# Rescheduling of the statistic, normalisation and rope steps in the three per-engine attention issue orders

A Trainium2 kernel in raw Bass, reviewed for correctness before it was run.

## The reference

~~~python
import math
import jax, jax.numpy as jnp
from jax import lax
import numpy as np
D_MODEL = 1024
BATCH = 1
SEQ = 512
DEPTH = 2
DEC_BATCH = 1
DEC_SEQ = 512
PAST_LEN = 128
DIFF_HEADS = 4
DIFF_DH = 64
DIFF_DV = 2 * DIFF_DH
DIFF_WIDTH = DIFF_HEADS * DIFF_DV
MLA_HEADS = 4
MLA_NOPE = 128
MLA_ROPE = 64
MLA_V = 128
Q_LORA = 256
KV_LORA = 128
MLA_WIDTH = MLA_HEADS * MLA_V
MIX_WIDTH = DIFF_WIDTH + MLA_WIDTH
IN_COLS = 3 * DIFF_WIDTH + Q_LORA + KV_LORA + MLA_ROPE
D_FF = ((8 * D_MODEL + 3 * 256 - 1) // (3 * 256)) * 256
ROPE_THETA = 10000.0
Q_BLOCK = 128
EPS = 1e-6
kernel_name = "hybrid_diffattn_mla_encoder"
def _rms(x, g):
    xf = x.astype(jnp.float32)
    y = xf * lax.rsqrt(jnp.mean(xf * xf, axis=-1, keepdims=True) + EPS)
    return (y * g.astype(jnp.float32)).astype(x.dtype)
def _rope(x, pos):
    d = x.shape[-1]
    half = d // 2
    inv = 1.0 / (ROPE_THETA ** (jnp.arange(half, dtype=jnp.float32) * 2.0 / d))
    ang = pos.astype(jnp.float32)[:, None] * inv[None, :]
    cos = jnp.cos(ang)[None, :, None, :]
    sin = jnp.sin(ang)[None, :, None, :]
    xf = x.astype(jnp.float32)
    x1, x2 = xf[..., :half], xf[..., half:]
    out = jnp.concatenate([x1 * cos - x2 * sin, x2 * cos + x1 * sin], axis=-1)
    return out.astype(x.dtype)
def _to_blocks(t):
    b, s = t.shape[:2]
    return t.reshape((b, s // Q_BLOCK, Q_BLOCK) + t.shape[2:]).swapaxes(0, 1)
def _from_blocks(t):
    nb, b, qb = t.shape[:3]
    return t.swapaxes(0, 1).reshape((b, nb * qb) + t.shape[3:])
def _diff_attention(q, k, v, lam, subln_g, lam_init):
    b, s = q.shape[:2]
    q = q.reshape(b, s, DIFF_HEADS, 2, DIFF_DH)
    k = k.reshape(b, s, DIFF_HEADS, 2, DIFF_DH)
    scale = DIFF_DH ** -0.5
    def blk(qb):
        sc = jnp.einsum('bqhcd,bkhcd->bhcqk', qb, k).astype(jnp.float32) * scale
        p = jax.nn.softmax(sc, axis=-1)
        a = p[:, :, 0] - lam * p[:, :, 1]
        return jnp.einsum('bhqk,bkhe->bqhe', a.astype(v.dtype), v)
    o = _from_blocks(lax.map(blk, _to_blocks(q)))
    o = _rms(o, subln_g) * (1.0 - lam_init)
    return o.reshape(b, s, DIFF_WIDTH)
def _mla_attention(q_nope, q_pe, k_nope, k_pe, v):
    b, s = q_nope.shape[:2]
    scale = (MLA_NOPE + MLA_ROPE) ** -0.5
    def blk(qs):
        qn, qp = qs
        sc = (jnp.einsum('bqhd,bkhd->bhqk', qn, k_nope)
              + jnp.einsum('bqhr,bkr->bhqk', qp, k_pe)).astype(jnp.float32) * scale
        p = jax.nn.softmax(sc, axis=-1)
        return jnp.einsum('bhqk,bkhd->bqhd', p.astype(v.dtype), v)
    o = _from_blocks(lax.map(blk, (_to_blocks(q_nope), _to_blocks(q_pe))))
    return o.reshape(b, s, MLA_WIDTH)
def _layer(x, pos, l, attn_norm, w_in, lam_q1, lam_k1, lam_q2, lam_k2, diff_subln,
           q_a_norm, w_q_b, kv_a_norm, w_kv_b, w_o, ffn_norm, w_gate, w_up, w_down):
    b, s, _ = x.shape
    h = _rms(x, attn_norm[l])
    z = h @ w_in[l]
    o1 = DIFF_WIDTH
    o2 = o1 + DIFF_WIDTH
    o3 = o2 + DIFF_WIDTH
    o4 = o3 + Q_LORA
    o5 = o4 + KV_LORA
    dq = _rope(z[..., :o1].reshape(b, s, 2 * DIFF_HEADS, DIFF_DH), pos)
    dk = _rope(z[..., o1:o2].reshape(b, s, 2 * DIFF_HEADS, DIFF_DH), pos)
    dv = z[..., o2:o3].reshape(b, s, DIFF_HEADS, DIFF_DV)
    c_q = z[..., o3:o4]
    c_kv = z[..., o4:o5]
    k_pe = z[..., o5:]
    lam_init = 0.8 - 0.6 * math.exp(-0.3 * l)
    lam = (jnp.exp(jnp.sum(lam_q1[l].astype(jnp.float32) * lam_k1[l].astype(jnp.float32)))
           - jnp.exp(jnp.sum(lam_q2[l].astype(jnp.float32) * lam_k2[l].astype(jnp.float32)))
           + lam_init)
    y_diff = _diff_attention(dq, dk, dv, lam, diff_subln[l], lam_init)
    qh = (_rms(c_q, q_a_norm[l]) @ w_q_b[l]).reshape(b, s, MLA_HEADS, MLA_NOPE + MLA_ROPE)
    q_nope = qh[..., :MLA_NOPE]
    q_pe = _rope(qh[..., MLA_NOPE:], pos)
    kvh = (_rms(c_kv, kv_a_norm[l]) @ w_kv_b[l]).reshape(b, s, MLA_HEADS, MLA_NOPE + MLA_V)
    k_nope = kvh[..., :MLA_NOPE]
    v = kvh[..., MLA_NOPE:]
    k_pe = _rope(k_pe[:, :, None, :], pos)[:, :, 0, :]
    y_mla = _mla_attention(q_nope, q_pe, k_nope, k_pe, v)
    x = x + jnp.concatenate([y_diff, y_mla], axis=-1) @ w_o[l]
    h = _rms(x, ffn_norm[l])
    x = x + (jax.nn.silu(h @ w_gate[l]) * (h @ w_up[l])) @ w_down[l]
    return x
def _trunk(x, attn_norm, w_in, lam_q1, lam_k1, lam_q2, lam_k2, diff_subln,
           q_a_norm, w_q_b, kv_a_norm, w_kv_b, w_o, ffn_norm, w_gate, w_up, w_down, final_norm):
    pos = jnp.arange(x.shape[1], dtype=jnp.int32)
    for l in range(DEPTH):
        x = _layer(x, pos, l, attn_norm, w_in, lam_q1, lam_k1, lam_q2, lam_k2, diff_subln,
                   q_a_norm, w_q_b, kv_a_norm, w_kv_b, w_o, ffn_norm, w_gate, w_up, w_down)
    return _rms(x, final_norm)
def setup_inputs(seed: int = 0) -> dict:
    key = jax.random.key(seed)
    ks = jax.random.split(key, 20)
    f32 = jnp.float32
    def w(k, shape, fan_in):
        return jax.random.normal(k, shape, f32) * (fan_in ** -0.5)
    def gain(k, shape):
        return 1.0 + 0.05 * jax.random.normal(k, shape, f32)
    return {
        "x_prompt": jax.random.normal(ks[0], (BATCH, SEQ, D_MODEL), f32),
        "x_sample": jax.random.normal(ks[1], (DEC_BATCH, DEC_SEQ, D_MODEL), f32),
        "attn_norm": gain(ks[2], (DEPTH, D_MODEL)),
        "w_in": w(ks[3], (DEPTH, D_MODEL, IN_COLS), D_MODEL),
        "lam_q1": 0.1 * jax.random.normal(ks[4], (DEPTH, DIFF_DH), f32),
        "lam_k1": 0.1 * jax.random.normal(ks[5], (DEPTH, DIFF_DH), f32),
        "lam_q2": 0.1 * jax.random.normal(ks[6], (DEPTH, DIFF_DH), f32),
        "lam_k2": 0.1 * jax.random.normal(ks[7], (DEPTH, DIFF_DH), f32),
        "diff_subln": gain(ks[8], (DEPTH, DIFF_DV)),
        "q_a_norm": gain(ks[9], (DEPTH, Q_LORA)),
        "w_q_b": w(ks[10], (DEPTH, Q_LORA, MLA_HEADS * (MLA_NOPE + MLA_ROPE)), Q_LORA),
        "kv_a_norm": gain(ks[11], (DEPTH, KV_LORA)),
        "w_kv_b": w(ks[12], (DEPTH, KV_LORA, MLA_HEADS * (MLA_NOPE + MLA_V)), KV_LORA),
        "w_o": w(ks[13], (DEPTH, MIX_WIDTH, D_MODEL), MIX_WIDTH),
        "ffn_norm": gain(ks[14], (DEPTH, D_MODEL)),
        "w_gate": w(ks[15], (DEPTH, D_MODEL, D_FF), D_MODEL),
        "w_up": w(ks[16], (DEPTH, D_MODEL, D_FF), D_MODEL),
        "w_down": w(ks[17], (DEPTH, D_FF, D_MODEL), D_FF),
        "final_norm": gain(ks[18], (D_MODEL,)),
    }
def reference(x_prompt, x_sample, attn_norm, w_in, lam_q1, lam_k1, lam_q2, lam_k2, diff_subln,
              q_a_norm, w_q_b, kv_a_norm, w_kv_b, w_o, ffn_norm, w_gate, w_up, w_down, final_norm):
    y_prompt = _trunk(x_prompt, attn_norm, w_in, lam_q1, lam_k1, lam_q2, lam_k2, diff_subln,
                      q_a_norm, w_q_b, kv_a_norm, w_kv_b, w_o, ffn_norm, w_gate, w_up, w_down, final_norm)
    y_sample = _trunk(x_sample, attn_norm, w_in, lam_q1, lam_k1, lam_q2, lam_k2, diff_subln,
                      q_a_norm, w_q_b, kv_a_norm, w_kv_b, w_o, ffn_norm, w_gate, w_up, w_down, final_norm)
    return (y_prompt, y_sample)
_drawn_inputs = setup_inputs
def setup_inputs(seed=0):
    import zlib
    import numpy as np
    out = dict(_drawn_inputs(seed))
    spreads = {}
    factors = {'q_a_norm': 8.0, 'kv_a_norm': 5.657}
    for name, (base, spread) in spreads.items():
        noise = np.random.default_rng([zlib.crc32(name.encode()), seed]).standard_normal(out[name].shape)
        drawn = base * np.exp(spread * noise) if base else spread * noise
        out[name] = __import__('jax').numpy.asarray(drawn.astype(out[name].dtype))
    for name, factor in factors.items():
        out[name] = (out[name] * factor).astype(out[name].dtype)
    return out
~~~

## The kernel before

This version passed the check below.

Parts that the change does not touch are left out, as marked.

~~~python
from contextlib import ExitStack
import math
import numpy as np
import concourse.bass as bass
from concourse import mybir
from concourse.alu_op_type import AluOpType as ALU
ACT = mybir.ActivationFunctionType
F32 = mybir.dt.float32
F32R = mybir.dt.float32r
I32 = mybir.dt.int32
AX_X = mybir.AxisListType.X
P = 128
D = 1024
KT = D // P
T = 512
NT = T // P
L = 2
B = 2
H = 4
DH = 64
ROPE = 64
NOPE = 128
QL = 256
KVL = 128
FF = 2816
FT = FF // P
FC = FT // 2
CH = 1024
EPS = 1e-6
DIFF_SCALE = DH ** -0.5
MLA_SCALE = (NOPE + ROPE) ** -0.5
LAM_INIT = [0.8 - 0.6 * math.exp(-0.3 * l) for l in range(L)]
SEED = 64
CHUNKS = ([f"dv{j}" for j in range(4)] + ["q0", "k0", "q1", "ckv", "k1", "q2", "k2", "q3", "k3"]
          + ["cq0", "cq1", "kpe", "pe", "kvb", "qn"] + [f"oa{j}" for j in range(4)] + [f"ob{j}" for j in range(4)])
NCH = len(CHUNKS)
FCH = 6
RAW = 3
WS_ATT = 3
WS_FFN = 6
assert NCH % RAW == 0 and NCH % WS_ATT == 0 and FCH % RAW == 0 and FCH % WS_FFN == 0
CHUNKS_LAYER = B * NCH + FC * FCH
UNITS = 2 * H * NT
PE_FILL = {
    0: ["Pa k1"], 1: ["Pb k1"], 2: ["Pa q2"], 3: ["Pb q2"], 4: ["Pa k2"], 5: ["Pb k2"],
    6: ["Pa q3"], 7: ["Pb q3"], 8: ["Pa k3"], 9: ["Pb k3"], 10: ["P cq0"], 11: ["P cq1"], 12: ["Pa kpe"], 13: ["Pb kpe"],
    14: ["P kn0"], 15: ["P pe0", "P qn0"], 16: ["P vm0", "P vm1"], 17: ["P vm2", "P vm3"], 18: ["P kn1", "P qn1"],
    20: ["P kn2", "P qn2"], 21: ["P oa0"], 23: ["P oa1"], 24: ["P kn3", "P qn3"],
    26: ["P oa2"], 27: ["P oa3"], 28: ["P oa4"], 29: ["P oa5"], 30: ["P oa6"],
}
PE_STAT = {1: "ST ckv", 6: "ST y0", 10: "ST y1", 13: "ST cq", 16: "ST y2", 18: "ST y3", 25: "ST n"}
PE_SPREAD = {2: "RB ckv", 7: "RB y0", 11: "RB y1", 14: "RB cq", 17: "RB y2", 19: "RB y3", 26: "RB n"}
ACT_REST = {
    0: ["RH q1"], 2: ["RH k1"], 3: ["SH ckv"], 4: ["RH q2"], 6: ["RH k2"], 8: ["RH q3", "SH y0"], 10: ["RH k3"],
    11: ["LC cq0"], 12: ["SH y1", "LC cq1"], 14: ["RH kpe", "PH kn0", "SH cq"], 15: ["RH pe0", "PH qn0"],
    16: ["RH pe1", "PH vm0", "PH vm1"], 17: ["PH vm2", "PH vm3"], 18: ["SH y2", "PH kn1", "PH qn1"],
    20: ["SH y3", "PH kn2", "PH qn2", "SQ 0", "SQ 1"], 21: ["SQ 2", "SQ 3"], 22: ["SQ 4", "SQ 5"], 23: ["SQ 6", "SQ 7"],
    24: ["PH kn3", "PH qn3"],
}
DVE_REST = {
    0: ["RP q1"], 1: ["RL q1", "RQ ckv"], 2: ["RP k1"], 3: ["AP ckv"], 4: ["AL ckv", "RP q2"], 5: ["RL q2"],
    6: ["RQ y0", "RP k2"], 8: ["AP y0", "RP q3"], 9: ["AL y0", "RL q3"], 10: ["RQ y1", "RP k3"],
    12: ["AP y1"], 13: ["AL y1", "RQ cq"], 14: ["RP kpe", "AP cq", "RL kpe", "PL kn0", "AL cq"],
    15: ["RP pe0", "PL qn0", "RL pe0"], 16: ["RP pe1", "RQ y2", "PL vm0", "PL vm1"], 17: ["RL pe1", "PL vm2", "PL vm3"],
    18: ["AP y2", "RQ y3"], 19: ["AL y2", "PL kn1", "PL qn1"], 20: ["AP y3"], 21: ["AL y3", "PL kn2", "PL qn2"],
    22: ["YL 4", "XO oa0"], 24: ["XO oa1"], 25: ["PL kn3", "PL qn3", "RQ n"], 26: ["YL 5"],
    27: ["XO oa2"], 28: ["XO oa3"], 29: ["XO oa4"], 30: ["YL 6", "XO oa5"], 31: ["XO oa6"],
}
DVE_FIRST = {3: ["RL k1"], 7: ["RL k2"], 11: ["RL k3"]}
def order(text):
    return [tuple(int(w) if w.isdigit() else w for w in item.split()) for item in text]
def tensor_order():
    o = ["V", "P q0", "P k0", "P q1", "P ckv"]
    for i in range(UNITS):
        if i == 16:
            o += ["T 15", "P pe1"]
        o.append(f"S {i}")
        if i in PE_STAT:
            o.append(PE_STAT[i])
        late = [f"A {(i - 3) // 2}"] if i % 2 and 1 < i < 16 else []
        if i == 16:
            o.append("A 7")
        elif i % 2 and i > 17:
            o.append(f"A {(i - 3) // 2}")
        o += PE_FILL.get(i, []) + late
        if i in PE_SPREAD:
            o.append(PE_SPREAD[i])
        if i not in (0, 16):
            o.append(f"T {i - 1}")
    return order(o + ["P oa7", "T 31", "Pa ob0", "A 15", "Pa ob1", "Pb ob0", "Pb ob1"] + [f"P ob{n}" for n in range(2, KT)])
def scalar_order():
    o = ["V", "RH q0", "RH k0", "LC ckv"]
    for i in range(UNITS):
        if i == 16:
            o += ["TH 15"]
        o.append(f"EX {i}")
        if i % 4 == 1 and i > 4:
            o.append(f"YC {i // 4 - 1}")
        if i not in (0, 16):
            o.append(f"TH {i - 1}")
        o += ACT_REST.get(i, [])
    return order(o + ["TH 31", "SN 0", "SN 1", "YC 7"] + [f"SN {k}" for k in range(2, KT)])
def vector_order():
    o = ["V", "RP q0", "RL q0", "RP k0", "RL k0"]
    for i in range(UNITS):
        if i == 16:
            o += ["TL 14", "CB 15", "TL 15"]
        if i > 1 and i not in (16, 17):
            o.append(f"TL {i - 2}")
        if i not in (0, 16):
            o.append(f"CB {i - 1}")
        o += DVE_FIRST.get(i, [])
        o.append(f"MX {i}")
        o += DVE_REST.get(i, [])
    o += ["CB 31", "TL 30", "XO oa7", "AN 0", "AN 1", "TL 31", "AN 2", "LN 0", "AN 3", "YL 7", "LN 1"]
    for n in range(KT):
        o.append(f"XO ob{n}")
        if n + 4 < KT:
            o.append(f"AN {n + 4}")
        if n + 2 < KT:
            o.append(f"LN {n + 2}")
    return order(o)
TENSOR_ORDER, SCALAR_ORDER, VECTOR_ORDER = tensor_order(), scalar_order(), vector_order()
STATS = [s[1] for s in TENSOR_ORDER if s[0] == "RB"]
NSTAT = len(STATS)
TILES = []
for _s in TENSOR_ORDER:
    if _s[0] in ("P", "Pa"):
        TILES.append(_s[1])
TILE = {n: i for i, n in enumerate(TILES)}
NTILE = len(TILES)
assert NTILE == 42 and NTILE % 2 == 0 and NSTAT == 7
def numbered(names):
    return {n: i for i, n in enumerate(names)}
DV_MM = 7
ROPED = numbered([s[1] for s in VECTOR_ORDER if s[0] == "RP"])
ROPE_SPLITS = numbered([(n, c) for n in ROPED for c in range(2 if n[0] in "qp" else 1)])
PLAIN = numbered(["dv0", "dv1", "dv2", "dv3"] + [s[1] for s in VECTOR_ORDER if s[0] == "PL"])
LATENT = numbered([s[1] for s in SCALAR_ORDER if s[0] == "LC"])
OUTS = numbered([s[1] for s in VECTOR_ORDER if s[0] == "XO"])
SQUARED = numbered([(f"y{s[1]}", 0) if s[0] == "YC" else ("ckv", 0) if s[1] == "ckv" else ("cq", int(s[1][2])) if s[0] == "LC"
                    else ("n", s[1]) for s in SCALAR_ORDER if s[0] in ("LC", "SQ") or s[0] == "YC" and s[1] < H])
SQUARES = {}
for _s in STATS:
    _n = {"n": KT, "cq": 2}.get(_s, 1)
    _at = sum(len(v) for v in SQUARES.values())
    SQUARES[_s] = list(range(_at, _at + _n))
NSQ = sum(len(v) for v in SQUARES.values())
NSQ_LAYER = B * NSQ + 2 * KT
NADD = KT
NADD_LAYER = B * NADD + 2 * KT
NSTAT_LAYER = B * NSTAT + 2
NEV = 2 * 16 + 16
RSQRT_LINKS = 12
def chunk_of(tile):
    if tile in ("pe0", "pe1"):
        return CHUNKS.index("pe")
    if tile[:2] == "qn":
        return CHUNKS.index("qn")
    if tile[:2] in ("kn", "vm"):
        return CHUNKS.index("kvb")
    if tile[0] == "o":
        return CHUNKS.index(tile[:2] + str(int(tile[2]) // 2))
    return CHUNKS.index(tile)
CHUNK_FREE = [0, 1, 2, 6] + [DV_MM + max(TILE[t] for t in TILES if chunk_of(t) == j) for j in range(4, NCH)]
NMM = DV_MM + NTILE
FMM = 8 + 2 * KT
FCHUNK_FREE = [2, 3, 6, 7, FMM - 1, FMM - 1]
PRE_LAM = 4
PRE_DVE = PRE_LAM + 4 * L
FINAL = KT + RSQRT_LINKS + 1 + KT
FINAL_ADD = [FINAL * b + KT for b in range(B)]
FINAL_DG = [FINAL * b + KT + RSQRT_LINKS + 1 for b in range(B)]
FINAL_T = [FINAL_DG[b] + k + 1 for b in range(B) for k in range(KT)]
FINAL_SQ = [FINAL * b + k - 1 if k >= 2 else FINAL_ADD[0] * b for b in range(B) for k in range(KT)]
def e_buffer(ev):
    return ev % 6 if ev < 32 else (ev + 2) % 6
def e_before(ev):
    unit = lambda x: x // 2 if x < 32 else x - 16
    old = [x for x in range(ev) if e_buffer(x) == e_buffer(ev)]
    return unit(old[-1]) if old else unit(max(x for x in range(NEV) if e_buffer(x) == e_buffer(ev))) - UNITS
class Count:
    def __init__(self, sem, half=0, step=0, layer=None, seed=SEED, before=0, unit=1):
        self.sem, self.half, self.step, self.seed, self.before, self.unit = sem, half, step, seed, before, unit
        self.layer = layer if layer is not None else B * half + FC * step
    def half_at(self, l, b, j):
        return l * (self.layer * self.unit) + b * (self.half * self.unit) + (self.seed + (self.before + j + 1) * self.unit)
    def step_at(self, l, c, j):
        at = self.before + B * self.half
        return l * (self.layer * self.unit) + c * (self.step * self.unit) + (self.seed + (at + j + 1) * self.unit)
    def layer_at(self, l, j):
        return l * (self.layer * self.unit) + (self.seed + (j + 1) * self.unit)
def encoder_trunk(nc, xT, watt, wffn, tables, gains, lam, out):
    with ExitStack() as ctx:
        KB = 1024
        cursor = [nc.sbuf_base + (-nc.sbuf_base) % 64]
        def region(size):
            at = cursor[0]
            cursor[0] += size
            return at
        def at(name, shape, offset, dt=F32):
            return nc.alloc_sbuf_tensor_at(name, shape, dt, offset=offset)
        def psum(name):
            return ctx.enter_context(nc.psum_tensor(name, [P, T], F32))
        r_x = region(32 * KB)
        r_h = region(32 * KB)
        r_yv = region(32 * KB)
        r_raw = region(RAW * 4 * KB)
        r_w = region(WS_ATT * 8 * KB)
        r_qk = region(24 * KB)
        r_at = region(16 * KB)
        r_e = region(8 * KB)
        r_ckv = region(4 * KB)
        r_s = region(16 * KB)
        r_c = region(4 * KB + 1024 + 256 * 5 )
        assert cursor[0] <= nc.sbuf_usable_end, (cursor[0], nc.sbuf_usable_end)
        x = at("x", [P, B, KT, T], r_x)
        h0 = [at(f"h0_{s}", [P, KT, T], r_h + i * 16 * KB, F32R) for i, s in enumerate(("hi", "lo"))]
        h1 = [at(f"h1_{s}", [P, KT, T], r_yv + i * 16 * KB, F32R) for i, s in enumerate(("hi", "lo"))]
        ydiff = [at(f"ydiff_{s}", [P, H, T], r_yv + i * 8 * KB, F32R) for i, s in enumerate(("hi", "lo"))]
        v = [at(f"v_{s}", [P, NT, H * P], r_yv + (16 + i * 8) * KB, F32R) for i, s in enumerate(("hi", "lo"))]
        raw = at("raw", [P, RAW, CH], r_raw)
        w = [[at(f"w_{s}{n}", [P, CH], r_w + (n * 8 + i * 4) * KB, F32R) for i, s in enumerate(("hi", "lo"))]
             for n in range(WS_FFN)]
        qd = [[[at(f"qd{n}{c}_{s}", [P, T], r_qk + (n * 12 + c * 4 + i * 2) * KB, F32R)
                for i, s in enumerate(("hi", "lo"))] for c in range(2)] for n in range(2)]
        kd = [[at(f"kd{n}_{s}", [P, T], r_qk + (n * 12 + 8 + i * 2) * KB, F32R)
               for i, s in enumerate(("hi", "lo"))] for n in range(2)]
        cq = [[at(f"cq{n}_{s}", [P, T], r_qk + (n * 4 + i * 2) * KB, F32R)
               for i, s in enumerate(("hi", "lo"))] for n in range(2)]
        kpe = [at(f"kpe_{s}", [P, T], r_qk + (8 + i * 2) * KB, F32R) for i, s in enumerate(("hi", "lo"))]
        ckv = [at(f"ckv_{s}", [P, T], r_ckv + i * 2 * KB, F32R) for i, s in enumerate(("hi", "lo"))]
        ymla = [[at(f"ymla{n}_{s}", [P, T], (r_qk + (12 + n * 4 + i * 2) * KB) if n < 3 else r_ckv + i * 2 * KB, F32R)
                 for i, s in enumerate(("hi", "lo"))] for n in range(H)]
        qpe = [at(f"qpe{n}", [P, T], r_h + n * 2 * KB, F32R) for n in range(H)]
        qn = [[at(f"qn{n}_{s}", [P, T], r_h + (16 + n * 4 + i * 2) * KB, F32R)
               for i, s in enumerate(("hi", "lo"))] for n in range(2)]
        kn = [[at(f"kn{n}_{s}", [P, T], r_h + (24 + n * 4 + i * 2) * KB, F32R)
               for i, s in enumerate(("hi", "lo"))] for n in range(2)]
        aT = [[at(f"aT{n}_{s}", [P, NT, 2 * P], r_at + (n * 8 + i * 4) * KB, F32R)
               for i, s in enumerate(("hi", "lo"))] for n in range(2)]
        u = [[[at(f"u{t}{b}_{s}", [P, T], r_at + (t * 8 + b * 4 + i * 2) * KB, F32R)
               for i, s in enumerate(("hi", "lo"))] for b in range(B)] for t in range(2)]
        h0_t = at("h0_t", [P, KT, T], r_h + 16 * KB)
        h1_t = at("h1_t", [P, KT, T], r_yv + 16 * KB)
        ydiff_t = at("ydiff_t", [P, H, T], r_yv + 8 * KB)
        cq_t = [at(f"cq_t{n}", [P, T], r_qk + (n * 4 + 2) * KB) for n in range(2)]
        ckv_t = at("ckv_t", [P, T], r_ckv + 2 * KB)
        e = [at(f"e{n}", [P, T], r_e + n * 2 * KB if n < 4 else r_s + n * 2 * KB) for n in range(6)]
        silu = [at(f"silu{n}", [P, T], r_e + n * 2 * KB) for n in range(2)]
        gated = [at(f"gated{n}", [P, T], r_e + (4 + n * 2) * KB) for n in range(2)]
        sq = [at(f"sq{n}", [P, T], r_s + n * 2 * KB) for n in range(2)]
        acc = at("acc", [P, T], r_s + 4 * KB)
        dg = at("dg", [P, NT, P], r_s + 6 * KB)
        r1 = at("r1", [P, T], r_s + 12 * KB)
        r2 = at("r2", [P, T], r_s + 14 * KB)
        cs = at("cs", [P, 2, T], r_c)
        small = [r_c + 4 * KB]
        def little(name, n, dt=F32):
            o = small[0]
            small[0] += -(-n * 4 // 32) * 32
            assert small[0] <= cursor[0], name
            return at(name, [P, n], o, dt)
        ident = little("ident", P)
        masks = little("masks", 4)
        ones = little("ones", P)
        g = little("g", 4 * L * KT + KT)
        gsmall = little("gsmall", L * 4)
        gsub = little("gsub", L)
        lamv = little("lamv", 2 * L)
        mx = little("mx", NEV)
        ls = little("ls", NEV)
        rc = little("rc", 4)
        ms = [little(f"ms{n}", NT) for n in range(3)]
        yi = little("yi", NT, I32)
        yy = little("yy", NT)
        zero = little("zero", 1)
        lamt = e[0]
        bank = [psum(f"bank{n}") for n in range(8)]
        tail = 7
        def sem(name):
            return ctx.enter_context(nc.semaphore(name))
        s_load = sem("constants_loaded")
        s_xload = [sem(f"x_loaded{b}") for b in range(B)]
        s_raw = [Count(sem(f"raw_loaded{n}"), half=NCH // RAW, step=FCH // RAW, seed=0, unit=16) for n in range(RAW)]
        s_hi = Count(sem("weights_hi"), NCH, FCH)
        s_lo = Count(sem("weights_lo"), NCH, FCH)
        s_mm = Count(sem("projection_done"), NMM, FMM)
        s_plain_hi = Count(sem("plain_hi"), len(PLAIN))
        s_plain_lo = Count(sem("plain_lo"), len(PLAIN))
        s_rope_read = Count(sem("rope_bank_read"), len(ROPED))
        s_roped = Count(sem("roped"), len(ROPED))
        s_rope_hi = Count(sem("rope_hi"), len(ROPE_SPLITS))
        s_rope_lo = Count(sem("rope_lo"), len(ROPE_SPLITS))
        s_latent = Count(sem("latent_copied"), len(LATENT))
        s_xo = Count(sem("output_added"), len(OUTS))
        s_score = Count(sem("scores_done"), NEV)
        s_max = Count(sem("max_done"), NEV)
        s_exp = Count(sem("exp_done"), NEV)
        s_prob = Count(sem("probs_done"), UNITS)
        s_tr = Count(sem("transposed"), UNITS)
        s_at_hi = Count(sem("aT_hi"), UNITS)
        s_at_lo = Count(sem("aT_lo"), UNITS)
        s_av = Count(sem("av_done"), UNITS // 2)
        s_oc = Count(sem("diff_out_copied"), H)
        s_ym_hi = Count(sem("latent_out_hi"), H)
        s_ym_lo = Count(sem("latent_out_lo"), H)
# ... lines 308 to 320 left out
        LINKS_HALF = NSTAT * RSQRT_LINKS + 3 * 16 + 16
# ... lines 322 to 341 left out
        def rope_target(name):
            if name == "kpe":
                return [kpe], None
            n = int(name[-1])
            if name[0] == "p":
# ... lines 347 to 353 left out
        def normed_target(name, q):
            if name[0] == "y":
                n = int(name[1])
                return [ydiff[s][:, n, :] for s in range(2)], ydiff_t[:, n, :]
            if name == "ckv":
                return [ckv[s][:] for s in range(2)], ckv_t[:]
            return [cq[q][s][:] for s in range(2)], cq_t[q][:]
        block = ctx.enter_context(nc.Block())
        @block.sync
# ... lines 363 to 439 left out
        def _(pe):
# ... lines 441 to 469 left out
            def project(l, b, name, halves):
                i = TILE[name]
                dst = bank[i % 2][:]
                wc = chunk(l, b, chunk_of(name))
                if name[0] in "qk" and name[1].isdigit() or name in ("ckv", "kpe", "cq0", "cq1"):
                    ops = [([wc[s][:, k * P:(k + 1) * P] for s in range(2)], [h0[s][:, k, :] for s in range(2)])
                           for k in range(KT)]
                elif name[:2] == "pe":
                    n = int(name[2])
                    pe.wait_ge(s_t_lo.sem, s_t_lo.half_at(l, b, SQUARES["cq"][1]))
                    ops = [([wc[s][:, k * 2 * P + n * P:k * 2 * P + (n + 1) * P] for s in range(2)],
                            [cq[k][s][:] for s in range(2)]) for k in range(2)]
                elif name[:2] == "qn":
                    n = int(name[2])
                    pe.wait_ge(s_t_lo.sem, s_t_lo.half_at(l, b, SQUARES["cq"][1]))
                    ops = [([wc[s][:, k * 4 * P + n * P:k * 4 * P + (n + 1) * P] for s in range(2)],
                            [cq[k][s][:] for s in range(2)]) for k in range(2)]
                elif name[:2] == "kn":
                    n = int(name[2])
                    pe.wait_ge(s_t_lo.sem, s_t_lo.half_at(l, b, SQUARES["ckv"][0]))
                    ops = [([wc[s][:, n * P:(n + 1) * P] for s in range(2)], [ckv[s][:] for s in range(2)])]
                elif name[:2] == "vm":
                    n = int(name[2])
                    ops = [([ckv[s][:, n * P:(n + 1) * P] for s in range(2)], [wc[s][:, 4 * P:8 * P] for s in range(2)])]
                else:
                    n = int(name[2])
# ... lines 496 to 499 left out
                    if name[1] == "a":
                        pe.wait_ge(s_t_lo.sem, s_t_lo.half_at(l, b, SQUARES["y3"][0]))
                lo, hi = {"all": (0, len(ops)), "a": (0, len(ops) // 2), "b": (len(ops) // 2, len(ops))}[halves]
                if lo == 0:
# ... lines 504 to 524 left out
            def scores(l, b, i):
                h, qt = i // NT, i % NT
                at_q = slice(qt * P, (qt + 1) * P)
                for c in range(2 if i < 16 else 1):
# ... lines 529 to 538 left out
                    else:
# ... lines 540 to 543 left out
                        product(pe, dst, [qn[h % 2][s][:, at_q] for s in range(2)], [kn[h % 2][s][:] for s in range(2)],
                                True, False)
                        last = stacked_product(pe, dst, qpe[h][:, at_q], [kpe[s][:] for s in range(2)], False)
                    last.then_inc(s_score.sem, 1)
            def transposes(l, b, i):
# ... lines 549 to 556 left out
            def apply_values(l, b, a):
# ... lines 558 to 566 left out
                if a == 8:
                    pe.wait_ge(s_plain_lo.sem, s_plain_lo.half_at(l, b, PLAIN["vm3"]))
                dst = bank[6][:, half * 2 * P:(half + 1) * 2 * P]
                for k in range(NT):
# ... lines 571 to 621 left out
            with pe.Fori(0, L) as l:
# ... lines 623 to 625 left out
                with pe.Fori(0, B) as b:
                    for step in TENSOR_ORDER:
                        kind = step[0]
                        if kind == "V":
                            values(l, b)
                        elif kind in ("P", "Pa", "Pb"):
                            project(l, b, step[1], {"P": "all", "Pa": "a", "Pb": "b"}[kind])
                        elif kind == "S":
                            scores(l, b, step[1])
                        elif kind == "T":
                            transposes(l, b, step[1])
                        elif kind == "A":
                            apply_values(l, b, step[1])
                        elif kind == "ST":
                            name = step[1]
                            if name == "n":
# ... lines 642 to 644 left out
                            sums(wait, (s_t.sem, s_t.half_at(l, b, SQUARES[name][0] - 1)),
                                 {"cq": sq, "ckv": sq[:1]}.get(name, [acc]))
                        elif kind == "RB":
                            spread((s_dg.sem, s_dg.half_at(l, b, STATS.index(step[1]))), s_rb.sem)
                ffn_step(l, 0, True)
# ... lines 650 to 659 left out
        def _(act):
# ... lines 661 to 695 left out
            def latent_copy(l, b, name):
                i = TILE[name]
                src = bank[i % 2][:]
                n = int(name[2]) if name[1] == "q" else 0
                stat = "cq" if name[1] == "q" else "ckv"
                act.wait_ge(s_mm.sem, s_mm.half_at(l, b, DV_MM + i))
                act.wait_ge(s_st.sem, s_st.half_at(l, b, STATS.index(stat) - 1))
# ... lines 703 to 734 left out
            with act.Fori(0, L) as l:
# ... lines 736 to 740 left out
                with act.Fori(0, B) as b:
                    for step in SCALAR_ORDER:
                        kind, what = step[0], step[-1]
                        if kind == "V":
                            for m in range(NT):
                                act.wait_ge(s_mm.sem, s_mm.half_at(l, b, 3 + m))
                                nc.scalar.activation(v[0][:, m, :], bank[2 + m][:], ACT.Copy).then_inc(s_plain_hi.sem, 1)
                        elif kind == "RH":
                            rope_his(l, b, what)
                        elif kind == "LC":
                            latent_copy(l, b, what)
                        elif kind == "PH":
                            plain_hi(l, b, what)
                        elif kind == "EX":
# ... lines 755 to 757 left out
                        elif kind == "YC":
                            head_out(l, b, what)
                        elif kind == "SH":
                            normed_hi(l, b, what)
                        elif kind == "SQ":
                            norm_square("tail", l, b, what)
                        elif kind == "SN":
# ... lines 765 to 787 left out
        def _(dve):
# ... lines 789 to 921 left out
            def stat_rsqrt(l, b, name, link):
                n = STATS.index(name)
                dve.wait_ge(s_rb.sem, s_rb.half_at(l, b, n - 1))
                width = {"ckv": KVL, "cq": QL, "n": D}.get(name, P)
                rsqrt_diagonal(link, width, bank[tail][:, 0:NT], (s_st.sem, s_st.half_at(l, b, n)), s_dg.sem)
            def stat_apply(l, b, name):
                dve.wait_ge(s_rb.sem, s_rb.half_at(l, b, STATS.index(name)))
                for q, n in enumerate(SQUARES[name]):
# ... lines 930 to 933 left out
                    else:
                        dve.wait_ge(s_latent.sem, s_latent.half_at(l, b, LATENT["ckv" if name == "ckv" else f"cq{q}"]))
                        o = 3 if name == "ckv" else 1 + q
                        nc.vector.scalar_tensor_tensor(src, src, gsmall[:, bass.ds(l * 4 + o, 1)], bank[tail][:], ALU.mult,
                                                       ALU.mult).then_inc(s_t.sem, 1)
# ... lines 939 to 956 left out
            with dve.Fori(0, L) as l:
# ... lines 958 to 960 left out
                with dve.Fori(0, B) as b:
                    link, n = chain(lambda j: s_link.half_at(l, b, j))
                    for step in VECTOR_ORDER:
                        kind, what = step[0], step[-1]
                        if kind == "V":
                            for m in range(NT):
                                dve.wait_ge(s_plain_hi.sem, s_plain_hi.half_at(l, b, m))
                                nc.vector.tensor_tensor(v[1][:, m, :], bank[2 + m][:], v[0][:, m, :].bitcast(F32),
                                                        ALU.subtract).then_inc(s_plain_lo.sem, 1)
                        elif kind == "RP":
                            rope(l, b, what)
                        elif kind == "RL":
                            rope_los(l, b, what)
                        elif kind == "XO":
                            add_output(l, b, what)
                        elif kind == "PL":
                            plain_lo(l, b, what)
                        elif kind == "MX":
                            for ev in ([2 * what, 2 * what + 1] if what < 16 else [16 + what]):
                                dve.wait_ge(s_score.sem, s_score.half_at(l, b, ev))
                                nc.vector.tensor_reduce(mx[:, ev:ev + 1], bank[2 + ev % 3][:], AX_X, ALU.max,
                                                        negate=True).then_inc(s_max.sem, 1)
                        elif kind == "CB":
                            combine(l, b, what, link)
                        elif kind == "TL":
                            dve.wait_ge(s_at_hi.sem, s_at_hi.half_at(l, b, what))
                            hi, lo = [aT[what // 2 % 2][s][:, :, (what % 2) * P:(what % 2 + 1) * P] for s in range(2)]
                            nc.vector.tensor_tensor(lo, bank[5][:].rearrange("p (k q) -> p k q", k=NT), hi.bitcast(F32),
                                                    ALU.subtract).then_inc(s_at_lo.sem, 1)
                        elif kind == "YL":
                            hi, lo = ymla[what - H]
                            dve.wait_ge(s_ym_hi.sem, s_ym_hi.half_at(l, b, what - H))
                            nc.vector.tensor_tensor(lo[:], bank[6][:], hi[:].bitcast(F32), ALU.subtract).then_inc(s_ym_lo.sem, 1)
                        elif kind == "RQ":
                            stat_rsqrt(l, b, what, link)
                        elif kind == "AP":
                            stat_apply(l, b, what)
                        elif kind == "AL":
                            stat_lo(l, b, what)
                        elif kind == "AN":
# ... lines 1001 to 1057 left out
def _attention_chunks(w_in, w_q_b, w_kv_b, w_o):
    width = H * 2 * DH
    parts = []
    for name in CHUNKS:
# ... lines 1062 to 1064 left out
        elif name[0] in "qk" and name[1].isdigit():
            h = int(name[1])
            base = (width if name[0] == "k" else 0) + 2 * h * DH
            a = _tile(w_in, _pair(base, base + DH))
        elif name == "kpe":
            base = 3 * width + QL + KVL
            a = _tile(w_in, _pair(base, base))
        elif name == "ckv":
            a = _tile(w_in, 3 * width + QL + np.arange(KVL))
        elif name[:2] == "cq":
            a = _tile(w_in, 3 * width + int(name[2]) * P + np.arange(P))
        elif name == "pe":
# ... lines 1077 to 1097 left out
def _tables():
# ... lines 1099 to 1101 left out
    cos = np.tile(np.cos(ang.astype(np.float64)), (4, 1))
    sin = np.tile(np.sin(ang.astype(np.float64)), (4, 1))
# ... lines 1104 to 1110 left out
def kernel(x_prompt, x_sample, attn_norm, w_in, lam_q1, lam_k1, lam_q2, lam_k2, diff_subln, q_a_norm, w_q_b, kv_a_norm,
# ... lines 1112 to 1135 left out
    args = [nc.dram_tensor(f"in_{n}", v.shape, F32, kind="ExternalInput").ap() for n, v in arrays.items()]
    out = nc.dram_tensor("out_yT", (B, P, KT, T), F32, kind="ExternalOutput").ap()
# ... lines 1138 to 1142 left out
~~~

## The change

The change shortens the latent-query path of the attention half by issuing its statistic steps earlier. The column sums for `cq` move up beside the `kpe` projection, its broadcast follows one unit sooner, its apply moves ahead of `MX 14`, and the `y1` chain moves up as well. The `y2` and `y3` steps and the `pe0`/`qn0` evacuations are shifted to points where their operands should be ready. Only the issue-order tables of the tensor, scalar and vector engines change, so the arithmetic and the semaphore numbering derived from those tables should stay as they were.

~~~diff
--- before.py
+++ after.py
@@ -42,32 +42,31 @@
 CHUNKS_LAYER = B * NCH + FC * FCH
 UNITS = 2 * H * NT
 PE_FILL = {
     0: ["Pa k1"], 1: ["Pb k1"], 2: ["Pa q2"], 3: ["Pb q2"], 4: ["Pa k2"], 5: ["Pb k2"],
-    6: ["Pa q3"], 7: ["Pb q3"], 8: ["Pa k3"], 9: ["Pb k3"], 10: ["P cq0"], 11: ["P cq1"], 12: ["Pa kpe"], 13: ["Pb kpe"],
+    6: ["Pa q3"], 7: ["Pb q3"], 8: ["Pa k3"], 9: ["Pb k3"], 10: ["P cq0"], 11: ["P cq1"], 12: ["Pa kpe", "ST cq"], 13: ["Pb kpe"],
     14: ["P kn0"], 15: ["P pe0", "P qn0"], 16: ["P vm0", "P vm1"], 17: ["P vm2", "P vm3"], 18: ["P kn1", "P qn1"],
     20: ["P kn2", "P qn2"], 21: ["P oa0"], 23: ["P oa1"], 24: ["P kn3", "P qn3"],
     26: ["P oa2"], 27: ["P oa3"], 28: ["P oa4"], 29: ["P oa5"], 30: ["P oa6"],
 }
-PE_STAT = {1: "ST ckv", 6: "ST y0", 10: "ST y1", 13: "ST cq", 16: "ST y2", 18: "ST y3", 25: "ST n"}
-PE_SPREAD = {2: "RB ckv", 7: "RB y0", 11: "RB y1", 14: "RB cq", 17: "RB y2", 19: "RB y3", 26: "RB n"}
+PE_STAT = {1: "ST ckv", 6: "ST y0", 10: "ST y1", 16: "ST y2", 19: "ST y3", 25: "ST n"}
+PE_SPREAD = {2: "RB ckv", 7: "RB y0", 10: "RB y1", 13: "RB cq", 17: "RB y2", 19: "RB y3", 26: "RB n"}
 ACT_REST = {
     0: ["RH q1"], 2: ["RH k1"], 3: ["SH ckv"], 4: ["RH q2"], 6: ["RH k2"], 8: ["RH q3", "SH y0"], 10: ["RH k3"],
-    11: ["LC cq0"], 12: ["SH y1", "LC cq1"], 14: ["RH kpe", "PH kn0", "SH cq"], 15: ["RH pe0", "PH qn0"],
+    11: ["LC cq0"], 12: ["SH y1", "LC cq1"], 14: ["SH cq", "RH kpe", "PH kn0"], 15: ["RH pe0", "PH qn0"],
     16: ["RH pe1", "PH vm0", "PH vm1"], 17: ["PH vm2", "PH vm3"], 18: ["SH y2", "PH kn1", "PH qn1"],
-    20: ["SH y3", "PH kn2", "PH qn2", "SQ 0", "SQ 1"], 21: ["SQ 2", "SQ 3"], 22: ["SQ 4", "SQ 5"], 23: ["SQ 6", "SQ 7"],
+    20: ["PH kn2", "PH qn2", "SH y3", "SQ 0", "SQ 1"], 21: ["SQ 2", "SQ 3"], 22: ["SQ 4", "SQ 5"], 23: ["SQ 6", "SQ 7"],
     24: ["PH kn3", "PH qn3"],
 }
 DVE_REST = {
     0: ["RP q1"], 1: ["RL q1", "RQ ckv"], 2: ["RP k1"], 3: ["AP ckv"], 4: ["AL ckv", "RP q2"], 5: ["RL q2"],
-    6: ["RQ y0", "RP k2"], 8: ["AP y0", "RP q3"], 9: ["AL y0", "RL q3"], 10: ["RQ y1", "RP k3"],
-    12: ["AP y1"], 13: ["AL y1", "RQ cq"], 14: ["RP kpe", "AP cq", "RL kpe", "PL kn0", "AL cq"],
-    15: ["RP pe0", "PL qn0", "RL pe0"], 16: ["RP pe1", "RQ y2", "PL vm0", "PL vm1"], 17: ["RL pe1", "PL vm2", "PL vm3"],
-    18: ["AP y2", "RQ y3"], 19: ["AL y2", "PL kn1", "PL qn1"], 20: ["AP y3"], 21: ["AL y3", "PL kn2", "PL qn2"],
+    6: ["RP k2", "RQ y0"], 8: ["AP y0", "RP q3"], 9: ["AL y0", "RL q3"], 10: ["RQ y1", "RP k3"],
+    11: ["AP y1"], 12: ["AL y1"], 13: ["RQ cq"], 14: ["RP kpe", "AL cq", "RL kpe", "PL kn0"], 16: ["RP pe1", "RQ y2", "PL vm0", "PL vm1"], 17: ["RL pe1", "PL vm2", "PL vm3"],
+    18: ["AP y2", "AL y2"], 19: ["PL kn1", "PL qn1", "RQ y3"], 20: ["AP y3"], 21: ["AL y3", "PL kn2", "PL qn2"],
     22: ["YL 4", "XO oa0"], 24: ["XO oa1"], 25: ["PL kn3", "PL qn3", "RQ n"], 26: ["YL 5"],
     27: ["XO oa2"], 28: ["XO oa3"], 29: ["XO oa4"], 30: ["YL 6", "XO oa5"], 31: ["XO oa6"],
 }
-DVE_FIRST = {3: ["RL k1"], 7: ["RL k2"], 11: ["RL k3"]}
+DVE_FIRST = {3: ["RL k1"], 7: ["RL k2"], 11: ["RL k3"], 14: ["AP cq"]}
 def order(text):
     return [tuple(int(w) if w.isdigit() else w for w in item.split()) for item in text]
 def tensor_order():
     o = ["V", "P q0", "P k0", "P q1", "P ckv"]
@@ -103,9 +102,9 @@
 def vector_order():
     o = ["V", "RP q0", "RL q0", "RP k0", "RL k0"]
     for i in range(UNITS):
         if i == 16:
-            o += ["TL 14", "CB 15", "TL 15"]
+            o += ["TL 14", "CB 15", "RP pe0", "PL qn0", "RL pe0", "TL 15"]
         if i > 1 and i not in (16, 17):
             o.append(f"TL {i - 2}")
         if i not in (0, 16):
             o.append(f"CB {i - 1}")
~~~

## The check

The check is the build for the chip, then a run in the instruction-level simulator with its race detector on. The run must end, and the outputs must be finite and agree with the reference within bounds. The ways it can end:

A. it passes
B. a data race: two accesses to the same memory (SBUF, PSUM or DRAM) that nothing orders, a PSUM bank conflict among them
C. a semaphore race: a wait that different increments can meet, or an increment or clear that is not ordered with a wait and can change what the wait sees
D. deadlock or hang: instructions wait on each other for ever, whether the build finds the cycle, the simulator stops, or the run times out
E. NaN or inf turns up in an output or on the way
F. wrong values: finite, but they differ from the reference by more than the check allows
G. a read of memory that was never written or still holds another tile's data, or an access out of bounds
H. the build refuses the kernel: no space, an operand or instruction that the hardware rules do not allow, or a check of the builder such as low-precision accumulation
I. the chip stops the program with an error

## The review, before the run

**Numbering.** Semaphore targets come from positions in the generated orders, so the relative orders were checked first.
- Tiles: the `P`/`Pa` sequence is unchanged. `NTILE` is 42, `cq0` is 9, `cq1` is 10 and `kpe` is 11.
- Statistics: the `RB` order is still ckv, y0, y1, cq, y2, y3, n. `RQ`, `AP`, `SH` and `AL` all follow the same order, so the `s_st`, `s_dg`, `s_rb` and `s_t` counts agree.
- `RP`, `RH` and `RL` still end kpe, pe0, pe1. `PH` and `PL` both run kn0, qn0, vm0 and onwards.
- `LC` and `YC` keep their order, so `SQUARED` is unchanged. The step multiset is the same, so loop totals match.

**Banks and buffers.**
- `ST cq` now sits between `Pa kpe` and `Pb kpe`. The open group is in bank 1 (11 % 2) and the statistic uses `bank[tail]`, bank 7, so the accumulation is not disturbed.
- Bank 7 reuse is guarded by the `s_t` wait on the previous statistic. For `cq` that is `AP y1`, now at vector unit 11.
- `acc` goes from `y3` to the `n` squares. `SH y3` still precedes `SQ 0` on the scalar engine, and it depends on `AP y3`, which is after `ST y3`.

**Waits, engine by engine.**
- Unit 10: tensor runs `S 10, ST y1, P cq0, RB y1, T 9`. `RB y1` needs `RQ y1`, which vector issues after `TL 8, CB 9, MX 10`. These need only `TH 8`, `EX 9` and `S 10`, all available before `T 9`. No cycle.
- Units 13 and 14: `RB cq` at tensor 13, `AP cq` before `MX 14`, `SH cq` after `TH 13`. Taken alone this is consistent.
- Unit 16 prefix: `RP pe0, PL qn0, RL pe0` need tensor and scalar steps from unit 15, which precede `T 15` and `TH 15`. No cycle.
- Unit 12 is the doubtful place. `tensor_order` appends the fill before the transpose, so the tensor engine issues:
  `S 12, Pa kpe, ST cq, T 11`.
  `scalar_order` appends `TH {i - 1}` before `ACT_REST`, so the scalar engine issues:
  `EX 12, TH 11, SH y1, LC cq1`.

`ST cq` sums both `sq` buffers (`{"cq": sq, ...}`), so it must wait for the second square, ("cq", 1). `SQUARED` is built from `SCALAR_ORDER`, and that entry comes from `LC cq1`. The second square is therefore made on the scalar engine, after `TH 11`.

`TH 11` evacuates the transposed unit from `bank[5]`, so it must wait for the twelfth `s_tr` increment of the half. That increment comes from `T 11`, and only eleven (units 0 to 10) have been issued by then. `T 11` stands behind `ST cq` in the tensor engine's in-order stream.

The loop closes: `ST cq` waits for `LC cq1`, which is behind `TH 11`, which waits for `T 11`, which is behind `ST cq`. No other engine can supply either increment. Vector stalls soon after, at `TL 11`.

The old order was safe. `ST cq` came after `S 13`, so `T 11` had already been issued in unit 12 and `LC cq1` could run. The new table moved the consumer ahead of `T 11` but left `12: ["SH y1", "LC cq1"]` where it was.

The bodies of `TH` and of the `ST` wait are not shown. However, a `TH` that did not wait for the transpose, or an `ST cq` that skipped the second square, would have been a race in the version that passed.

This is reached in the first layer, first batch, unit 12, before any output is written. Numerics, shapes and SBUF layout are untouched.

**Least trusted place:** `12: ["Pa kpe", "ST cq"]` in `PE_FILL`.

Chances: A 4%, B 2%, C 1%, D 91%, E 0%, F 1%, G 0%, H 1%, I 0%.
Forecast: D.

## The result

The version deadlocked.

~~~text
DeadlockException: Deadlock detected!
simulate(): machine quiescent with 6 timeline(s) still parked — deadlock:
  core 0 I-2113: parked on SemWait { wait: SyncWait { sync_type: semaphore, id: 128, ant_name: Some("squares"), wait_mode: sem_ge_reg, wait_value: None, wait_reg: Some("PE_tmp_2110") }, receive_overhead_ns: 12 }
  core 0 I-4341: parked on SemWait { wait: SyncWait { sync_type: semaphore, id: 121, ant_name: Some("transposed"), wait_mode: sem_ge_reg, wait_value: None, wait_reg: Some("Activation_tmp_4338") }, receive_overhead_ns: 4 }
  core 0 I-5906: parked on SemWait { wait: SyncWait { sync_type: semaphore, id: 134, ant_name: Some("normed_hi"), wait_mode: sem_ge_reg, wait_value: None, wait_reg: Some("DVE_tmp_5903") }, receive_overhead_ns: 7 }
  core 0 I-5908: parked on DeviceAcquire { device: Engine { engine: DVE, component: WAIT_STAGE }, role: OTHER, parts: DeviceParts { mask: 65535, mode: 0 } }
  core 0 I-7447: parked on SemWait { wait: SyncWait { sync_type: semaphore, id: 107, ant_name: Some("weights_lo"), wait_mode: sem_ge_reg, wait_value: None, wait_reg: Some("SP_tmp_405") }, receive_overhead_ns: 0 }
  core 0 I-864: parked on SemWait { wait: SyncWait { sync_type: semaphore, id: 108, ant_name: Some("projection_done"), wait_mode: sem_ge_reg, wait_value: None, wait_reg: Some("Pool_tmp_860") }, receive_overhead_ns: 8 }
  Core 0: ACT waits for PE, PE waits for ACT.
  The program has branches, so an instruction said to be still to come may never run.
  Core 0: ACT is stuck at I-4341 (EventSemaphore, just before kernel.py:719): transposed (Sem121) is 75 and must be >= 76. PE I-1565 (Matmult, kernel.py:554) adds 1 on each pass of its loop, and PE is stuck in that loop at I-2113; 31 more instructions would add to it.
  Core 0: PE is stuck at I-2113 (EventSemaphore, just before kernel.py:447): squares (Sem128) is 76 and must be >= 77. ACT I-3934 (Activation, kernel.py:683) adds 1 on each pass of its loop, and ACT is stuck in that loop at I-4341; 30 more instructions would add to it.
  Core 0: DVE is stuck at I-5906 (TensorTensor, kernel.py:942): normed_hi (Sem134) is 74 and must be >= 75. ACT I-3968 (Activation, kernel.py:688) adds 1 on each pass of its loop, and ACT is stuck in that loop at I-4341; 30 more instructions would add to it.
  Core 0: PL is stuck at I-864 (RegisterAlu, just before kernel.py:398): projection_done (Sem108) is 82 and must be >= 83. PE I-1254 (Matmult, kernel.py:337) adds 1 on each pass of its loop, and PE is stuck in that loop at I-2113; 96 more instructions would add to it.
[cut]
~~~

## The repair

A later version passed the same check. Against the failing version:

~~~diff
--- before.py
+++ after.py
@@ -46,23 +46,24 @@
     6: ["Pa q3"], 7: ["Pb q3"], 8: ["Pa k3"], 9: ["Pb k3"], 10: ["P cq0"], 11: ["P cq1"], 12: ["Pa kpe", "ST cq"], 13: ["Pb kpe"],
     14: ["P kn0"], 15: ["P pe0", "P qn0"], 16: ["P vm0", "P vm1"], 17: ["P vm2", "P vm3"], 18: ["P kn1", "P qn1"],
     20: ["P kn2", "P qn2"], 21: ["P oa0"], 23: ["P oa1"], 24: ["P kn3", "P qn3"],
     26: ["P oa2"], 27: ["P oa3"], 28: ["P oa4"], 29: ["P oa5"], 30: ["P oa6"],
 }
 PE_STAT = {1: "ST ckv", 6: "ST y0", 10: "ST y1", 16: "ST y2", 19: "ST y3", 25: "ST n"}
 PE_SPREAD = {2: "RB ckv", 7: "RB y0", 10: "RB y1", 13: "RB cq", 17: "RB y2", 19: "RB y3", 26: "RB n"}
 ACT_REST = {
     0: ["RH q1"], 2: ["RH k1"], 3: ["SH ckv"], 4: ["RH q2"], 6: ["RH k2"], 8: ["RH q3", "SH y0"], 10: ["RH k3"],
-    11: ["LC cq0"], 12: ["SH y1", "LC cq1"], 14: ["SH cq", "RH kpe", "PH kn0"], 15: ["RH pe0", "PH qn0"],
+    11: ["LC cq0"], 12: ["SH y1"], 14: ["SH cq", "RH kpe", "PH kn0"], 15: ["RH pe0", "PH qn0"],
     16: ["RH pe1", "PH vm0", "PH vm1"], 17: ["PH vm2", "PH vm3"], 18: ["SH y2", "PH kn1", "PH qn1"],
     20: ["PH kn2", "PH qn2", "SH y3", "SQ 0", "SQ 1"], 21: ["SQ 2", "SQ 3"], 22: ["SQ 4", "SQ 5"], 23: ["SQ 6", "SQ 7"],
     24: ["PH kn3", "PH qn3"],
 }
+ACT_FIRST = {12: ["LC cq1"]}
 DVE_REST = {
     0: ["RP q1"], 1: ["RL q1", "RQ ckv"], 2: ["RP k1"], 3: ["AP ckv"], 4: ["AL ckv", "RP q2"], 5: ["RL q2"],
     6: ["RP k2", "RQ y0"], 8: ["AP y0", "RP q3"], 9: ["AL y0", "RL q3"], 10: ["RQ y1", "RP k3"],
     11: ["AP y1"], 12: ["AL y1"], 13: ["RQ cq"], 14: ["RP kpe", "AL cq", "RL kpe", "PL kn0"], 16: ["RP pe1", "RQ y2", "PL vm0", "PL vm1"], 17: ["RL pe1", "PL vm2", "PL vm3"],
     18: ["AP y2", "AL y2"], 19: ["PL kn1", "PL qn1", "RQ y3"], 20: ["AP y3"], 21: ["AL y3", "PL kn2", "PL qn2"],
     22: ["YL 4", "XO oa0"], 24: ["XO oa1"], 25: ["PL kn3", "PL qn3", "RQ n"], 26: ["YL 5"],
     27: ["XO oa2"], 28: ["XO oa3"], 29: ["XO oa4"], 30: ["YL 6", "XO oa5"], 31: ["XO oa6"],
 }
 DVE_FIRST = {3: ["RL k1"], 7: ["RL k2"], 11: ["RL k3"], 14: ["AP cq"]}
@@ -86,18 +87,19 @@
             o.append(PE_SPREAD[i])
         if i not in (0, 16):
             o.append(f"T {i - 1}")
     return order(o + ["P oa7", "T 31", "Pa ob0", "A 15", "Pa ob1", "Pb ob0", "Pb ob1"] + [f"P ob{n}" for n in range(2, KT)])
 def scalar_order():
     o = ["V", "RH q0", "RH k0", "LC ckv"]
     for i in range(UNITS):
         if i == 16:
             o += ["TH 15"]
+        o += ACT_FIRST.get(i, [])
         o.append(f"EX {i}")
         if i % 4 == 1 and i > 4:
             o.append(f"YC {i // 4 - 1}")
         if i not in (0, 16):
             o.append(f"TH {i - 1}")
         o += ACT_REST.get(i, [])
     return order(o + ["TH 31", "SN 0", "SN 1", "YC 7"] + [f"SN {k}" for k in range(2, KT)])
 def vector_order():
     o = ["V", "RP q0", "RL q0", "RP k0", "RL k0"]
~~~

## Which parts matter

Each of these was run through the same check:

- only the part of the repair at lines 60 to 60 (from `DVE_REST = {`) of the failing version: deadlocked, as before
- the repair without its part at lines 55 to 55 (from `11: ["LC cq0"], 12: ["SH y1", "LC cq1"], 14: ["SH cq", "RH kpe", "PH k`) of the failing version: deadlocked, as before

## Why

**The fault.** The new table entry `12: ["Pa kpe", "ST cq"]` puts the `cq` column sums into the tensor engine's fill for unit 12. `tensor_order` appends the fill before `o.append(f"T {i - 1}")`. The scalar entry `12: ["SH y1", "LC cq1"]` stayed where it was, and `scalar_order` appends `TH {i - 1}` before `ACT_REST`.

In code order, unit 12 therefore reads:
- Tensor engine: `S 12`, `Pa kpe`, `ST cq`, then `T 11`.
- Scalar engine: `EX 12`, `TH 11`, `SH y1`, then `LC cq1`.

`ST cq` stands before `T 11`, and `TH 11` stands before `LC cq1`. `ST cq` needs the second `cq` square, which `LC cq1` makes. `TH 11` needs the transposes that `T 11` makes. Each engine waits for a step that the other has queued behind its own wait.

**The numbers.** `s_tr` has 32 counts per half and a seed of 64, so `T 11` of the first layer and first batch brings it to 64 + 12 = 76. The tool has ACT stuck with `transposed (Sem121) is 75 and must be >= 76`.

In `SQUARED` the order is ckv, y0, y1, cq0, cq1, so `("cq", 1)` has index 4. With eight norm squares ahead of the half, the target is 64 + 8 + 5 = 77. The tool has PE stuck with `squares (Sem128) is 76 and must be >= 77`. The eight is inferred, because the declaration of that counter is left out; `NSQ_LAYER = B * NSQ + 2 * KT` fits it.

The others are victims. DVE waits on `normed_hi`; by the vector order this is `AL y1` in unit 12, which needs `SH y1`, also behind `TH 11`. Pool waits for `projection_done` 83 = 64 + 7 + 12, which is tile 11, `kpe`. Its second half, `Pb kpe`, comes after the stuck `ST cq`.

The version before was safe because `13: "ST cq"` came one unit later, after `T 11`.

**The repair.** It leaves `ST cq` early and moves its producer. `LC cq1` leaves `ACT_REST`, goes into `ACT_FIRST = {12: ["LC cq1"]}`, and `o += ACT_FIRST.get(i, [])` places it before `EX 12`. It is then ahead of `TH 11`. Its visible waits are on `P cq1` (tensor unit 11) and on `ST y1` (tensor unit 10), both issued before `ST cq`. The cycle is gone, so this is a cure and silences nothing.

The part runs agree. The `ACT_FIRST` definition alone deadlocked, since nothing reads it. The repair with `LC cq1` still in `ACT_REST` also deadlocked. By reading, the step then stands twice, and `numbered` keeps the later position of a repeated name. A wait on `("cq", 1)` would again aim at the copy behind `TH 11`. That run's message is not printed, so this is a reading. The line in `scalar_order` was not tried by itself or left out by itself (not run).

The other moves of the change remain in the version that passed, so none of them is a fault by itself, among them the `y1`, `y2` and `y3` shifts, `AP cq` in `DVE_FIRST`, and the `pe0`/`qn0` steps before `TL 15`.

**Not settled.** The bodies of the `TH` steps and of the `ST` wait are left out; the two stuck waits confirm what they wait for. Moving `ST cq` back to unit 13 with the other moves kept should also break the cycle (not run).

## On a chip

Yes, the kernel would hang on a chip too, because the two waits can never be met whatever the timing. This rests on the code's order and on the Trainium skill's page "Debugging Trainium Hangs", which lists an unsatisfiable set of semaphore waits as a cause of hangs; its page "TensorE: Matmul & The Clock Gate" says that matmuls stay in program order and that ScalarE's queue is strict FIFO, so neither engine would step past its wait.

## The review in hindsight

The review was right in letter, place and mechanism. The deciding step was to expand both generators for unit 12 and set the two streams side by side: `S 12, Pa kpe, ST cq, T 11` against `EX 12, TH 11, SH y1, LC cq1`. Its count, that `TH 11` needs "the twelfth `s_tr` increment" with only eleven issued, is the tool's 75 against 76.

It also handled the unseen bodies well. It argued from the version that passed: a `TH` or `ST cq` without those waits would already have been a race.

One detail is wrong: "Vector stalls soon after, at `TL 11`." `TL 11` comes in vector unit 13, since the order appends `TL {i - 2}`. The entry `12: ["AL y1"]` comes before it and needs `SH y1`, which the scalar engine has queued behind `TH 11`. The tool accordingly shows DVE waiting on `normed_hi`, not on the transposed halves. Expanding the vector engine's unit 12 like the other two would have shown this. The forecast does not depend on it.

## What to carry to other kernels

When a step moves earlier in one engine's issue order, write out that unit's full sequence for every engine and find the step that produces its operand. If the producer stands behind a wait for something that the moved step now precedes, the two engines deadlock. Moving the producer forward as well can be the cure, but remove it from its old place: here the repair with the old entry left in still deadlocked.
